# A change to a kernel

A Trainium2 kernel in raw Bass. Each change is traced through the code before it is run; then its result is given, and at the end why.

## The inputs

From the reference program:

~~~python
D_MODEL = 1024
BATCH = 1
SEQ = 512
DEPTH = 2
DEC_BATCH = 8
DEC_SEQ = 8
PAST_LEN = 2048
PAGE_SIZE = 128
N_A_LAYERS = DEPTH // 2
N_B_LAYERS = DEPTH - N_A_LAYERS
A_EXPAND = 128
A_HEADS = D_MODEL // A_EXPAND
A_DK = A_EXPAND
A_DV = D_MODEL // A_HEADS
A_CHUNK = 64
B_HEADS = 16
B_HEAD_DIM = D_MODEL // B_HEADS
Q_BLOCK = 128
D_FF = ((8 * D_MODEL // 3 + 255) // 256) * 256
RMS_EPS = 1e-6
MASK_VALUE = -1e30
MIN_F = 1e-30
kernel_name = 'hgrn2_fox_yoco_step'
F32 = jnp.float32
_drawn_inputs = setup_inputs
def setup_inputs(seed: int = 0) -> dict:
    key = jax.random.key(seed)
    ks = jax.random.split(key, 24)
    n_pages = PAST_LEN // PAGE_SIZE
    n_used = DEC_BATCH * n_pages
    n_pool = (5 * n_used + 3) // 4
    res = (2 * DEPTH) ** -0.5
    sd = D_MODEL ** -0.5
    def nrm(k, shape, s):
        return s * jax.random.normal(k, shape, F32)
    def gain(k, shape):
        return 1.0 + 0.05 * jax.random.normal(k, shape, F32)
    page_table = jax.random.permutation(ks[6], n_pool)[:n_used].reshape(DEC_BATCH, n_pages).astype(jnp.int32)
    return {
        'x_prompt': nrm(ks[0], (BATCH, SEQ, D_MODEL), 1.0),
        'x_sample': nrm(ks[1], (DEC_BATCH, DEC_SEQ, D_MODEL), 1.0),
        'state_hgrn': nrm(ks[2], (N_A_LAYERS, DEC_BATCH, A_HEADS, A_DK, A_DV), 0.5),
        'cache_k': nrm(ks[3], (n_pool, PAGE_SIZE, B_HEADS, B_HEAD_DIM), 1.0),
        'cache_v': nrm(ks[4], (n_pool, PAGE_SIZE, B_HEADS, B_HEAD_DIM), 1.0),
        'cache_logf': jax.nn.log_sigmoid(3.0 + jax.random.normal(ks[5], (n_pool, PAGE_SIZE, B_HEADS), F32)),
        'page_table': page_table,
        'a_norm': gain(ks[7], (N_A_LAYERS, D_MODEL)),
        'a_w_in': nrm(ks[8], (N_A_LAYERS, D_MODEL, 2 * A_HEADS * A_DK + 2 * A_HEADS * A_DV), sd),
        'a_lb': nrm(ks[9], (N_A_LAYERS, A_HEADS * A_DK), 0.5),
        'a_onorm': gain(ks[10], (N_A_LAYERS, A_DV)),
        'a_w_out': nrm(ks[11], (N_A_LAYERS, A_HEADS * A_DV, D_MODEL), sd * res),
        'kv_norm': gain(ks[12], (D_MODEL,)),
        'w_kvf': nrm(ks[13], (D_MODEL, 2 * B_HEADS * B_HEAD_DIM + B_HEADS), sd),
        'b_f': 3.0 + nrm(ks[14], (B_HEADS,), 0.1),
        'k_norm': gain(ks[15], (B_HEAD_DIM,)),
        'b_norm': gain(ks[16], (N_B_LAYERS, D_MODEL)),
        'b_wq': nrm(ks[17], (N_B_LAYERS, D_MODEL, B_HEADS * B_HEAD_DIM), sd),
        'q_norm': gain(ks[18], (N_B_LAYERS, B_HEAD_DIM)),
        'b_wo': nrm(ks[19], (N_B_LAYERS, B_HEADS * B_HEAD_DIM, D_MODEL), sd * res),
        'ffn_norm': gain(ks[20], (DEPTH, D_MODEL)),
        'w_gate_up': nrm(ks[21], (DEPTH, D_MODEL, 2 * D_FF), sd),
        'w_down': nrm(ks[22], (DEPTH, D_FF, D_MODEL), (D_FF ** -0.5) * res),
    }
def setup_inputs(seed=0):
    import zlib
    import numpy as np
    out = dict(_drawn_inputs(seed))
    spreads = {}
    factors = {'cache_logf': 2.934, 'a_onorm': 3.198, 'b_norm': 8.0, 'q_norm': 8.0}
    for name, (base, spread) in spreads.items():
        noise = np.random.default_rng([zlib.crc32(name.encode()), seed]).standard_normal(out[name].shape)
        drawn = base * np.exp(spread * noise) if base else spread * noise
        out[name] = __import__('jax').numpy.asarray(drawn.astype(out[name].dtype))
    for name, factor in factors.items():
        out[name] = (out[name] * factor).astype(out[name].dtype)
    return out
~~~

## The kernel

This version passes the check below. Parts that the changes do not touch are left out, as marked.

~~~python
from contextlib import ExitStack
import numpy as np
import concourse.bass as bass
from concourse import mybir
F32 = mybir.dt.float32
F32R = mybir.dt.float32r
I32 = mybir.dt.int32
ACT = mybir.ActivationFunctionType
ALU = mybir.AluOpType
AX = mybir.AxisListType
P = 128
D = 1024
# ... lines 13 to 1466 left out
                    key(n, 3)
                if n % 2 == 0 and 2 <= n <= KSTEPS:
                    group_max(n // 2 - 1)
                    if n % SEQ_STEPS == 0:
                        maximum(n // SEQ_STEPS - 1)
                if turned is not None and n < KSTEPS:
                    unit_copy(2 * turned + 1)
                for c in range(NB):
                    for half in range(2):
                        if n == prob_step(c, half):
                            probability(c, 2 * half + 1)
                    if n == prob_step(c, 1):
                        new_probabilities(c)
                        sums(c)
                for c in range(NB):
                    if n == out_step(c):
                        finish(c)
                if turned is not None and n >= KSTEPS:
                    unit_copy(2 * turned + 1)
                if t is not None:
                    unit_max(2 * t)
                    unit_max(2 * t + 1)
                if n < KSTEPS and n % SEQ_STEPS == TAIL_AT:
                    tail(n // SEQ_STEPS)
                if t is not None:
                    unit_scale(2 * t)
                    unit_scale(2 * t + 1)
                if n == 0:
                    queries(1)
                if n % SEQ_STEPS == 2 and 2 <= n // SEQ_STEPS + 1 < NB:
                    queries(n // SEQ_STEPS + 1)
            raw, high, low = (r[:, KD:2 * KD, :] for r in k.ring)
            dve.wait_ge(nextw["high"], 2)
            dve.tensor_tensor(low, raw, high.bitcast(F32), ALU.subtract).then_inc(nextw["second"], 1)
class Split:
    def __init__(self, k, oT, high, low):
        self.k, self.o, self.high, self.low = k, oT[:].rearrange("p (k n) -> p k n", n=T), high, low
        self.rounded, self.rest = k.sem("sr_high"), k.sem("sr_low")
    def scalar(self, act):
        for f in range(KD):
            act.activation(self.high[:, f, :], self.o[:, f, :], ACT.Copy).then_inc(self.rounded, 1)
    def vector(self, dve):
        for f in range(KD):
            dve.wait_ge(self.rounded, f + 1)
            dve.tensor_tensor(self.low[:, f, :], self.o[:, f, :], self.high[:, f, :].bitcast(F32), ALU.subtract).then_inc(self.rest, 1)
A22, A11, S1, S3, A12, S2, S4 = range(7)
def fast_products():
    return ((A11, 0, 0), (S1, 1, 2), (S2, 4, 0), (A12, 2, 1), (S3, 5, 0), (S4, 3, 2), (A22, 6, 0))
def trunk(k, name, gains, layer, w_first, split=None, heads=None, ready=0, begun=0, small=None, spilled=False):
    nc, ps, gain = k.nc, k.ps, gains[f"ffn{layer}"]
    e = {n: k.sem(f"{name}_{n}") for n in (
        "weighed", "high", "low", "used", "freed", "streamed", "squared", "added", "summed", "logged", "rstd", "xhigh", "xlow",
        "gated", "silu", "scaled", "product", "parthigh", "partlow", "poollow", "multiplied", "taken", "snapped", "gained", "crossed",
        "combhigh", "comblow")}
    loaded = [k.sem(f"{name}_loaded{s}") for s in range(2)]
    fetched, later = ([k.sem(f"{name}_{n}{s}") for s in range(2)] for n in ("fetched", "later"))
    sums = {x: [k.sem(f"{name}_sum{x}_{s}") for s in range(2)] for x in (S1, S2, S4)}
    restored = [k.sem(f"{name}_restored{f}") for f in range(KD)] if spilled else []
    chunks = [(0, 4), (4, 10), (10, 16), (16, KF)]
    C = len(chunks)
    ROWS = KD // 2
    UNITS = [("o", f) for f in range(KD)]
    for c, (first, end) in enumerate(chunks):
        UNITS += [("g", i) for i in range(first + (1 if c else 0), end)]
        if c < C - 1:
            UNITS += [("g", end)]
        UNITS += [("d", c, j) for j in range(ROWS)]
    TAIL = len(UNITS)
    if heads:
        UNITS += [("f", 0)] + [(g, j) for g in "qkv" for j in range(KD)]
    N = len(UNITS)
    sources = {"o": (w_first, 0), "f": (k.w["w_kvf"], 2 * D), "q": (k.w["b_wq"][0], 0), "k": (k.w["w_kvf"], 0), "v": (k.w["w_kvf"], D)}
    sh, sl = k.fh[:, 0:KD, :], k.fh[:, KD:2 * KD, :]
    def kind(n):
        return UNITS[n][0] if 0 <= n < N else ""
    def width(n):
        return BH if kind(n) == "f" else P
    def plain(n):
        return n if n < KD else KD + n - TAIL
    def bank(n):
# ... lines 1547 to 1553 stand in the diff
    SLOTS, AHEAD = 5, 3
    chunk_of = {i: c for c, (first, end) in enumerate(chunks) for i in range(first, end)}
    unit_at = {u: n for n, u in enumerate(UNITS)}
    def place(m, pos):
        return ps[:, BANKS[m % 2][PRODUCTS[pos][2]], 0:HALF]
    def pairs_of(n):
        if kind(n) == "g":
            return list(range(KD // 2))
        first, end = chunks[UNITS[n][1]]
        return list(range(first // 2, end // 2))
    def mixed(n):
        return UNITS[n - 1][1] if kind(n - 1) == "g" else None
    def own(n):
        return kind(n) == "d" and mixed(n) is not None and chunk_of[mixed(n)] == UNITS[n][1]
    def parted(n):
        if kind(n - 1) == "g":
            i = UNITS[n - 1][1]
            return i if i != chunks[chunk_of[i]][0] or i == 0 else None
        if kind(n - 1) == "d" and UNITS[n - 1][2] == ROWS - 1 and UNITS[n - 1][1] < C - 1:
            return chunks[UNITS[n - 1][1] + 1][0]
        return None
    take, snap = {}, {}
    for n in fast:
        m = n - KD
        if mixed(n) is not None:
            take[m - 1, 6] = len(take)
        for pos in range(S):
            if kind(n) == "d" or pos in (3, 4, 5):
                take[m, pos] = len(take)
            elif pos < 3:
                snap[m, pos] = len(snap)
    def wait_low(eng, s):
        m, pos = divmod(s - 1, S)
        pooled = m * len(POOLED) + sum(x <= pos for x in POOLED)
        if pooled:
            eng.wait_ge(e["poollow"], pooled)
        eng.wait_ge(e["partlow"], s - pooled)
    def combined(t):
        return 3 * (t // 2) + t % 2
    def crossings(t):
        return 4 * (t // 2) + t % 2
    with ExitStack() as st:
        sb = lambda n, shape, dt=F32: k.sb(st, f"{name}_{n}", shape, dt)
        wraw, wh, wl = k.ring
        flat = lambda ap: ap.rearrange("p k n -> p (k n)")
        rings = [flat(wraw[:])] + [flat(r[:]) for r in k.ring_plain]
        if small is None:
            small = sb("small", [P, 7 * T])
            up = k.fh_plain[:, 21 * T:22 * T]
        else:
            up = small[:, 7 * T:8 * T]
        gate = ps[:, 4:6, 0:HALF]
        kept = small[:, 0:2 * T].rearrange("p (s a n) -> p s a n", s=2, a=2)
        sq, up = small[:, 0:2 * T].rearrange("p (a n) -> p a n", a=2), up.rearrange("p (a n) -> p a n", a=2)
        even = small[:, 2 * T:2 * T + 3 * HALF].rearrange("p (b n) -> p b n", b=3)
        odd = small[:, 2 * T + 3 * HALF:6 * T].rearrange("p (b n) -> p b n", b=5)
        rstd = small[:, 6 * T:7 * T]
        if heads:
            heads.room(st, nc.alloc_sbuf_tensor_at("ai_parts", [P, 4, T], F32R, offset=nc.sbuf_base - 4 * 7 * T))
            heads.past.room(st, k.xT_at)
        else:
            turned, copied, stored, ended = (k.sem("y_" + n) for n in ("turned", "copied", "stored", "ended"))
            rows = [r[:, 0:5 * SEQ].rearrange("p (c n) -> p c n", c=5) for r in (k.xh_plain, k.xl_plain)]
        flat_h, flat_l = flat(k.fh[:]), flat(k.fl[:])
        XQ, HQ = KD // 2, 3
        rest = 2 * 3 * XQ * HALF
        slots = [[flat_l[:, rest + (part * SLOTS + s) * 4 * P:rest + (part * SLOTS + s + 1) * 4 * P] for s in range(SLOTS)] for part in range(2)]
        def blocks_of(t, part):
            if t < KD:
                most = flat((k.xh, k.xl)[part][:]).rearrange("p (b q n) -> p b q n", b=4, q=XQ)
                more = flat_l[:, part * 3 * XQ * HALF:(part + 1) * 3 * XQ * HALF].rearrange("p (b q n) -> p b q n", b=3, q=XQ)
                return most, more, t // 2
            h = flat_h[:, part * 7 * HQ * HALF:(part + 1) * 7 * HQ * HALF].rearrange("p (b q n) -> p b q n", b=7, q=HQ)
            i = t - KD
            return h[:, 0:4], h[:, 4:7], (i - chunks[chunk_of[i]][0]) // 2
        def combination(t, part, b):
            most, more, q = blocks_of(t, part)
            return most[:, b, q, :] if b < 4 else more[:, b - 4, q, :]
        def combinations(t, part, group):
            most, more, q = blocks_of(t, part)
# ... lines 1634 to 1655 left out
        with nc.Block() as block:
# ... lines 1657 to 1713 left out
            def _(pe):
# ... lines 1715 to 1757 left out
                def product(n, pos):
# ... lines 1759 to 1762 left out
                    if pos in POOLED:
                        pe.wait_ge(e["poollow"], m * len(POOLED) + POOLED.index(pos) + 1)
# ... lines 1765 to 1941 left out
            def _(pool):
# ... lines 1943 to 1956 left out
                for n in range(N):
                    if heads:
                        heads.past_gpsimd(pool, n - TAIL)
                    if n in fast:
                        for pos in POOLED:
# ... lines 1962 to 1975 left out
            def _(dve):
# ... lines 1977 to 1982 left out
                                      ).then_inc(e["weighed"], 1)
                def low_part(s):
                    if s >= S * F or s % S in POOLED:
                        return
                    m, pos = divmod(s, S)
                    dve.wait_ge(e["parthigh"], s + 1)
                    dve.tensor_tensor(slot(s, 1), operand(m, PRODUCTS[pos][0]), slot(s, 0).bitcast(F32), ALU.subtract).then_inc(e["partlow"], 1)
                def add(n):
                    x = halves(k.xT[:, n, :])
                    if spilled:
                        dve.wait_ge(restored[n], 16)
                    dve.wait_ge(e["used"], n + 1)
                    dve.tensor_tensor(x, x, out(n), ALU.add).then_inc(e["streamed"], 1)
                    dve.wait_ge(e["streamed"], n + 1)
                    dve.sem_inc(e["freed"], 1)
                def cross(t):
                    if t < KD:
                        dve.wait_ge(e["gained"], t + 1)
                    else:
                        dve.wait_ge(e["product"], t - KD + 1)
                    if t % 2 == 0:
                        dve.tensor_tensor(even[:, 2, :], even[:, 0, :], even[:, 1, :], ALU.subtract).then_inc(e["crossed"], 1)
                        return
                    dve.tensor_tensor(odd[:, 3, :], odd[:, 1, :], even[:, 1, :], ALU.subtract).then_inc(e["crossed"], 1)
                    dve.wait_ge(e["crossed"], crossings(t) + 1)
                    dve.scalar_tensor_tensor(odd[:, 2, :], odd[:, 3, :], -1.0, even[:, 0, :], ALU.mult, ALU.subtract).then_inc(e["crossed"], 1)
                    dve.wait_ge(e["crossed"], crossings(t) + 2)
                    dve.scalar_tensor_tensor(odd[:, 4, :], odd[:, 2, :], -1.0, odd[:, 0, :], ALU.mult, ALU.subtract).then_inc(e["crossed"], 1)
                def low_combinations(t, which):
                    g = groups(t)[which]
                    dve.wait_ge(e["combhigh"], combined(t) + which + 1)
                    dve.tensor_tensor(combinations(t, 1, g), source(g), combinations(t, 0, g).bitcast(F32), ALU.subtract
                                      ).then_inc(e["comblow"], 1)
                def accumulate(f):
                    dve.wait_ge(e["squared"], f + 1)
                    if f % KD > 1:
                        dve.wait_ge(e["added"], f // KD * (KD - 1) + f % KD - 1)
                    dve.tensor_tensor(rstd[:], rstd[:], sq[:, f % 2, :], ALU.add).then_inc(e["added"], 1)
                def low(f):
                    dve.wait_ge(e["xhigh"], f + 1)
                    dve.tensor_tensor(k.xl[:, f, :], k.xT[:, f, :], k.xh[:, f, :].bitcast(F32), ALU.subtract).then_inc(e["xlow"], 1)
                def evict(n, pos):
                    m, i = n - KD, UNITS[n][1]
                    before = {3: 0, 4: 1, 5: 2}
                    if kind(n) == "d":
                        j = UNITS[n][2]
                        tile, half = ((0, 0), (1, 1), (0, 1), (0, 0), (1, 1), (0, 1), (1, 0))[pos]
                        dst = k.xT[:, 2 * j + tile, half * HALF:(half + 1) * HALF]
                        if pos in before:
                            dve.wait_ge(e["taken"], take[m, before[pos]] + 1)
                    else:
                        tile = 1
                        src = {3: kept[:, i % 2, 0, :], 4: up[:, i % 2, :], 5: kept[:, i % 2, 1, :]}[pos]
                        dst = {3: gate[:, 0, :], 4: up[:, i % 2, :], 5: gate[:, 1, :]}[pos]
                        dve.wait_ge(e["snapped"], snap[m, before[pos]] + 1)
                    dve.wait_ge(e["multiplied"], S * m + pos + 1)
                    if kind(n) == "d":
                        src = dst
                    elif pos in (3, 5) and i > 0:
                        dve.wait_ge(e["scaled"], i)
                    dve.tensor_tensor(dst, src, place(m, pos), ALU.add if tile else ALU.subtract).then_inc(e["taken"], 1)
                def gated(n):
                    m, i = n - KD, UNITS[n][1]
                    dve.wait_ge(e["taken"], take[m, 5] + 1)
                    if i == 0:
                        dve.wait_ge(e["rstd"], 1)
                    dve.tensor_tensor(gate, gate, halves(rstd[:]), ALU.mult).then_inc(e["gated"], 1)
                def scale_gate(i):
                    dve.wait_ge(e["silu"], i + 1)
                    dve.tensor_tensor(kept[:, i % 2], gate, halves(rstd[:]), ALU.mult).then_inc(e["scaled"], 1)
                def multiply(i, m):
                    dst = odd if i % 2 else even
                    dve.wait_ge(e["scaled"], i + 1)
                    dve.wait_ge(e["comblow"], combined(KD + i))
                    dve.wait_ge(e["multiplied"], S * (m + 1))
                    dve.tensor_tensor(dst[:, 0, :], kept[:, i % 2, 0, :], place(m, 6), ALU.mult).then_inc(e["taken"], 1)
                    dve.tensor_tensor(dst[:, 1, :], kept[:, i % 2, 1, :], up[:, i % 2, :], ALU.mult).then_inc(e["product"], 1)
                if split:
                    split.vector(dve)
                for n in range(N):
                    if kind(n) == "o":
                        if n == KD - 1:
                            low_part(0)
                        add(n)
                        cross(n)
                        for g in range(len(groups(n))):
                            low_combinations(n, g)
                        if n > 0:
                            accumulate(n)
                    elif n in fast:
                        i, t = mixed(n), parted(n)
                        last = heads and n > TAIL - ROWS
                        for pos in range(S):
                            if pos == 0 and i is not None:
                                multiply(i, n - 1 - KD)
                                if own(n):
                                    cross(KD + t)
                            if kind(n) == "d" or pos in (3, 4, 5):
                                evict(n, pos)
                            if t is not None:
                                if pos == 1 and not own(n):
                                    cross(KD + t)
                                if pos == (1 if own(n) else 4):
                                    low_combinations(KD + t, 0)
                                if pos == (1 if own(n) else 6) and t % 2:
                                    low_combinations(KD + t, 1)
                            if last and pos in (1, 2):
                                low(2 * UNITS[n][2] - 3 + pos)
                            if kind(n) == "g" and pos == 5:
                                gated(n)
                            low_part(S * (n - KD) + pos + 2)
                            if last and pos in (3, 4) and 2 * UNITS[n][2] - 5 + pos > 0:
                                accumulate(KD + 2 * UNITS[n][2] - 5 + pos)
                            if n == TAIL - 1 and pos in (3, 5):
                                weigh(TAIL + (pos - 3) // 2)
                            if kind(n) == "g" and pos == 6:
                                scale_gate(UNITS[n][1])
                        if heads and n == TAIL - 1:
                            for f in (KD - 2, KD - 1):
                                low(f)
                            for f in (KD - 2, KD - 1):
                                accumulate(KD + f)
                    else:
                        weigh(n + 2)
                        if n == TAIL:
                            dve.wait_ge(e["rstd"], 2)
                        heads.copy_out(dve, n - TAIL, out(n), rstd, e["used"], plain(n) + 1, e["freed"])
                        heads.vector(dve, n - TAIL)
                if heads:
                    for n in range(N, N + 3):
                        heads.vector(dve, n - TAIL)
                else:
                    dve.wait_ge(turned, KD)
                    dve.tensor_copy(rows[1][0:NS, 4, SEQ - P:SEQ], ps[0:NS, turned_bank(KD - 1) + 1, 0:P]).then_inc(ended, 1)
class AttentionInputs:
    def __init__(self, k, row_stored, past, pages):
        self.k, self.row_stored, self.past, self.pages = k, row_stored, past, pages
        fh, fl = k.fh_plain, k.fl_plain
        self.kf, self.qf = fh[:, 0:KD * T], fh[:, KD * T:2 * KD * T]
        self.vrows, self.krows = (fl[:, i * 5 * D:(i + 1) * 5 * D].rearrange("p (c n) -> p c n", c=5) for i in range(2))
        self.sq = fh[:, 2 * KD * T:2 * KD * T + 4 * T].rearrange("p (a n) -> p a n", a=4)
        self.z, self.v = fh[0:BH, 2 * KD * T + 4 * T:2 * KD * T + 5 * T], fl[:, 10 * D:10 * D + 2 * T].rearrange("p (a n) -> p a n", a=2)
        self.raw = fl[:, 10 * D + 2 * T:10 * D + 4 * T].rearrange("p (a n) -> p a n", a=2)
        self.ab, self.lf = self.v[0:BH, 0, :], self.v[0:BH, 1, :]
        self.c4 = k.fl[:].rearrange("p k n -> p (k n)")[0:BH, 5 * D:5 * D + 4 * SEQ].rearrange("p (s n) -> p s n", s=4)
        self.units = [("f", 0)] + [(g, j) for g in "qkv" for j in range(KD)]
        self.first_value, self.group = 1 + 2 * KD, 4
    def room(self, st, parts):
        k = self.k
        self.sqh, self.sql = parts[:, 0:2, :], parts[:, 2:4, :]
        self.e = {n: k.sem("ai_" + n) for n in (
            "copied", "vcopied", "squared", "summed", "logged", "rstd", "scaled", "keysturned", "keyrows", "valturned", "valrows",
            "consts", "ones", "averaged", "sqhigh", "sqlow", "fz", "fbias", "fabs", "fexp", "fln", "flog", "fturned", "frows", "fcum", "fc", "fstored", "cstored")}
        self.lfrows, self.bf = k.sb(st, "ai_lfrows", [P, 5, BH]), k.sb(st, "ai_bf", [BH, 1])
        self.tri, self.ones, self.headmean = (k.sb(st, "ai_" + n, [P, P]) for n in ("tri", "ones", "headmean"))
        self.average = k.sb(st, "ai_average", [P, P], F32R)
    def head(self, n):
        return 0 <= n < len(self.units) and self.units[n][0] in "qk"
    def value(self, n):
        return self.first_value <= n < len(self.units)
    def flat(self, n):
        which, j = self.units[n]
        return (self.qf if which == "q" else self.kf)[:, j * T:(j + 1) * T]
    def loads(self, sp):
        k, e = self.k, self.e
        sp.dma_start(self.bf[:], k.w["b_f"].rearrange("(p o) -> p o", o=1), allow_slow_non_contiguous=True).then_inc(e["consts"], 16)
# ... lines 2149 to 2471 left out
~~~

## The check

Each version is built for the chip and then run in the instruction-level simulator with its race detector on. The run must end, and the outputs must be finite and agree with the reference within bounds. A version can fail by a data race, a semaphore race, a deadlock, NaN or inf, wrong values, a read of memory that it has not written, or a refusal by the build. The simulator fills memory that was never written with NaN and refuses most reads of bytes that still belong to an earlier tile. The race detector takes semaphore waits and drains, with what follows from them, as order. Queue order serves between TensorE's matmuls and transposes, except in the row-tile case below; on another engine it does not order a compute instruction's write after an earlier compute instruction's read, whatever the distance. It also counts as data races, when nothing orders them, two engines on one PSUM bank and 32-partition quadrant, reads included; two matmuls from different row tiles of one tiling mode into one bank and quadrant; and two Pool instructions in which different Q7 cores both read or both write the same 16 partitions, the cores being counted from each operand's start partition. A wait on an engine's compute instruction covers its earlier compute instructions. Most reads of SBUF or PSUM bytes last written under another tensor's name are refused, padding included.

## Change 1, to the kernel above

~~~diff
--- before.py
+++ after.py
@@ -1547,7 +1547,7 @@
         return 2 * (plain(n) % 2)
     PRODUCTS = fast_products()
     S = len(PRODUCTS)
-    POOLED = (1, 3, 5)
+    POOLED = ()
     fast = list(range(KD, TAIL))
     F = len(fast)
     BANKS = ((0, 1, 2), (3, 6, 7))
~~~

### Trace

1. The diff has one hunk: `POOLED = (1, 3, 5)` becomes `POOLED = ()`. It touches `wait_low`, the `poollow` branch in PE `product`, the Pool loop `for pos in POOLED`, and the skip in DVE `low_part`. The semaphores are `poollow` and `partlow`. The memory is the low halves `slots[1][...]` in `k.fl`.

2. Arithmetic of `wait_low`. `pooled = m * 0 + 0 = 0`, so `if pooled` is skipped and `eng.wait_ge(e["partlow"], s - pooled)` asks for `partlow >= s`. That expects one DVE increment for every product index 0 to s-1. Python accepts the empty tuple in `sum`, `len` and `in`.

3. Pool side. `for pos in POOLED:` runs zero times, so Pool writes no low part and `poollow` stays 0. In the printed lines its two waiters both go away: `if pooled` is false, and `if pos in POOLED` in `product` is false. No stranded `poollow` wait is visible.

4. Legality of the moved work. The DVE instruction is `dve.tensor_tensor(slot(s, 1), operand(m, PRODUCTS[pos][0]), slot(s, 0).bitcast(F32), ALU.subtract)`, already issued for positions 0, 2, 4 and 6. Positions 1, 3 and 5 use factors 1, 2 and 3 or 5 through the same `operand`, whose body is left out. The instruction form is legal. Its input is gated by `dve.wait_ge(e["parthigh"], s + 1)`.

5. Does DVE call `low_part` for every s? The calls are `low_part(0)` at `n == KD - 1`, then `low_part(S * (n - KD) + pos + 2)` in the fast loop, with S = 7.
   - n = KD = 8: pos 0 gives s = 2, pos 1 gives 3, pos 6 gives 8.
   - n = 9: pos 0 gives 9, pos 6 gives 15.
   - Last fast unit: pos 4 gives s = S*F - 1, while pos 5 and 6 give S*F and above, which return.

   The sequence is 0, 2, 3, 4, and so on. Index 1 is never called. Before the change, index 1 was `1 % 7 = 1`, in POOLED, and Pool made it. Now nobody does.

6. Consequence for data. The low half of product 1 (unit KD, pos 1, `S1, 1, 2`) has no writer. PE needs that half as stationary operand; the matmul lines are left out, but the slot exists for that. In `flat_l` its place, if `slot` cycles through SLOTS = 5, is `slots[1][1]`, starting at `rest + 6 * 4 * P`. The first possible later writer is s = 6, which reuses the slot for a later product. The `more` blocks end at `rest = 2 * 3 * XQ * HALF`, so the combinations do not cover it either.

7. Could PE stop before reading it? The PE wait on `partlow` is left out; by the convention of `wait_low` it would be `partlow >= 2` for s = 1. DVE at n = 8, pos 0 has `mixed(8)` None because unit 7 is "o", does no evict at pos 0, and calls `low_part(2)`. That brings `partlow` to 2. So the wait would be met by the increment for index 2, and PE would go on to read the missing low half.

8. What do those bytes hold? The earlier lines that use this memory are left out. `k.fl_plain` is a second name over the same buffer for plain fp32 data, used for instance by `AttentionInputs`. If the region was untouched, the read meets memory never written. If an earlier phase wrote it through another name, the read is refused as stale. Only an earlier write under the name `k.fl` would let it through with an old number.

9. Does the count also break later? For s of at least 1, after `low_part(s)` the total is s, not s + 1. A consumer wanting s + 1 waits for `low_part(s + 1)`, issued at fast position s - 1 after the evict of product s - 1. Each intermediate step therefore can still proceed. The final total is S*F - 1, so the last product, wanting S*F, would never be released. This hang comes many products after the read of step 6, and rests on the left-out PE wait.

10. Other waits. `multiplied`, `taken`, `snapped` and `comblow` have increments and thresholds independent of POOLED in the printed lines. The shifted `partlow` count is only late for its consumers, so it opens no early read for other s.

11. Weighing. The missing `low_part(1)` is certain on every schedule. It is met first as PE's read of a slot half that nobody wrote. The count one short gives a hang at the end of the trunk if the read is let through. The forecast is a refused read of unwritten or stale bytes, with deadlock as the main alternative.

Verdict before the run: it reads memory that it has not written, or goes out of bounds (chance of passing: 3 in 100).

### Result

The version read memory that it had not written, or went out of bounds.

~~~text
RuntimeError: Attempt to read data for sbuf tensor f_l (id: 67) accessed memory that's potentially conflicting with
  - hg_gate (line 67, 
~~~

## Trying a fix

Steps 5, 6 and 8 found it: `low_part(1)` is never called. The message names `f_l` (id 67), the buffer of `slots`, read over earlier `hg_gate` bytes; its own line 67 is `hg_gate`'s, and the rest is cut. DVE must supply index 1 before index 2.

~~~diff
--- before.py
+++ after.py
@@ -2091,4 +2091,6 @@
                             if kind(n) == "g" and pos == 5:
                                 gated(n)
+                            if n == KD and pos == 0:
+                                low_part(1)
                             low_part(S * (n - KD) + pos + 2)
                             if last and pos in (3, 4) and 2 * UNITS[n][2] - 5 + pos > 0:
~~~

DVE now writes index 1 just before index 2, so `partlow` equals s + 1 after every `low_part(s)` and ends at S*F. The new wait, `parthigh >= 2`, is weaker than the `parthigh >= 3` that follows at once, and unit KD evicts nothing at pos 0, so no wait on product 1 comes first. The remaining risk is a left-out PE, ACT or Pool line that relied on Pool's share. Chance of passing: 84 in 100.

The patched version passed the check.

The run confirms that the missing `low_part(1)` was the fault: with it the refusal is gone and no second fault shows, though the version was not run on a chip. The cut message names neither the slot nor the reading instruction, and the lines of the TensorE read are left out; that the refused bytes were the low half of index 1 follows from this pass, since only that call was added. The patch cures the fault and gives up nothing of the change, since DVE still makes every low half. The prologue, right after `low_part(0)` at `n == KD - 1`, is another place for the call; no run shown here tested it.

## Why change 1 failed

The rule that decides the case is the check's: most reads of bytes last written under another tensor's name are refused. That index 1 has no writer comes from the code. Before the change, Pool's loop `for pos in POOLED` made that half, and index 1 stood in the skip list of `low_part`, so its missing call did no harm. A chip would be harmed too: nothing there refuses the read, so leftover bytes would be used as the low correction and the sums would be wrong (not run).

The trace in hindsight. The forecast was right. Step 5 decided it by listing the arguments of `low_part` and finding 1 absent; step 7 showed why the count need not stop the reader. One detail in step 4 is false: `operand` is called with `PRODUCTS[pos][0]`, which at positions 1, 3 and 5 is S1, A12 and S4, that is 2, 4 and 6; the step's numbers are the second entries, 1, 2 and 3. The verdict does not rest on it. The result settles the doubt in step 8: the bytes belonged to an earlier tensor rather than being never written. Steps 6, 7 and 9 rested in part on left-out lines, namely the body of `slot`, the TensorE matmul lines and the TensorE wait on `partlow`. The second fault, a count one short with a possible hang on the last product (step 9), was not seen in a run; the patched version lacks it, because `low_part(1)` brings the total back to S*F.

To carry over. When work is moved between engines by emptying a list of indices, enumerate the indices the receiving engine is called with, prologue included: a loop that runs two ahead needs its first two indices issued before its own first call, and a skip list can hide a missing one.
